# A change to a kernel

A Trainium2 kernel in Tile for eight cores. Each change is traced through the code before it is run; then its result is given, and at the end why.

## The inputs

From the reference program:

~~~python
D_MODEL = 1024
BATCH = 1
SEQ = 256
DEPTH = 2
HEAD_DIM = 64
A_HEADS = 4
IDX_HEADS = 8
IDX_DIM = 64
DSA_TOPK_MAX = 256
DSA_IDX_SCALE = (IDX_HEADS ** -0.5) * (IDX_DIM ** -0.5)
B_HEADS = 4
MOBA_BLOCK = 256
MOBA_TOPK = 3
MOBA_Q_CHUNK = 64
C_HEADS = 8
Q_BLOCK = 128
D_FF = 2816
ROPE_THETA = 10000.0
RMS_EPS = 1e-6
A_WIDTH = A_HEADS * HEAD_DIM
B_WIDTH = B_HEADS * HEAD_DIM
C_WIDTH = C_HEADS * HEAD_DIM
MIX_WIDTH = A_WIDTH + B_WIDTH + C_WIDTH
IN_SIZES = (A_WIDTH, HEAD_DIM, HEAD_DIM, IDX_HEADS * IDX_DIM, IDX_DIM, IDX_HEADS,
            B_WIDTH, B_WIDTH, B_WIDTH,
            C_WIDTH, C_WIDTH, C_WIDTH, C_HEADS, C_WIDTH)
IN_WIDTH = sum(IN_SIZES)
kernel_name = "hybrid_dsa_moba_fox_macaron"
_drawn_inputs = setup_float32
def setup_float32(seed: int = 0) -> dict:
    key = jax.random.key(0)
    ks = jax.random.split(key, 24)
    def w(k, shape, fan_in):
        return jax.random.normal(k, shape, jnp.float32) * (fan_in ** -0.5)
    def gain(k, shape):
        return 1.0 + 0.05 * jax.random.normal(k, shape, jnp.float32)
    return {
        "x": jax.random.normal(ks[0], (BATCH, SEQ, D_MODEL), jnp.float32),
        "ffn1_norm": gain(ks[1], (DEPTH, D_MODEL)),
        "ffn1_w_gate": w(ks[2], (DEPTH, D_MODEL, D_FF), D_MODEL),
        "ffn1_w_up": w(ks[3], (DEPTH, D_MODEL, D_FF), D_MODEL),
        "ffn1_w_down": w(ks[4], (DEPTH, D_FF, D_MODEL), D_FF),
        "mix_norm": gain(ks[5], (DEPTH, D_MODEL)),
        "w_in": w(ks[6], (DEPTH, D_MODEL, IN_WIDTH), D_MODEL),
        "forget_bias": jax.random.uniform(ks[7], (DEPTH, C_HEADS), jnp.float32, 1.0, 4.0),
        "a_q_norm": gain(ks[8], (DEPTH, HEAD_DIM)),
        "a_k_norm": gain(ks[9], (DEPTH, HEAD_DIM)),
        "b_q_norm": gain(ks[10], (DEPTH, HEAD_DIM)),
        "b_k_norm": gain(ks[11], (DEPTH, HEAD_DIM)),
        "c_q_norm": gain(ks[12], (DEPTH, HEAD_DIM)),
        "c_k_norm": gain(ks[13], (DEPTH, HEAD_DIM)),
        "w_out": w(ks[14], (DEPTH, MIX_WIDTH, D_MODEL), MIX_WIDTH),
        "ffn2_norm": gain(ks[15], (DEPTH, D_MODEL)),
        "ffn2_w_gate": w(ks[16], (DEPTH, D_MODEL, D_FF), D_MODEL),
        "ffn2_w_up": w(ks[17], (DEPTH, D_MODEL, D_FF), D_MODEL),
        "ffn2_w_down": w(ks[18], (DEPTH, D_FF, D_MODEL), D_FF),
    }
def setup_float32(seed=0):
    import zlib
    import numpy as np
    out = dict(_drawn_inputs(seed))
    spreads = {}
    factors = {'a_q_norm': 6.051,
     'a_k_norm': 5.381,
     'b_q_norm': 6.539,
     'b_k_norm': 7.018,
     'c_q_norm': 6.051,
     'c_k_norm': 5.632}
    for name, (base, spread) in spreads.items():
        noise = np.random.default_rng([zlib.crc32(name.encode()), seed]).standard_normal(out[name].shape)
        drawn = base * np.exp(spread * noise) if base else spread * noise
        out[name] = __import__('jax').numpy.asarray(drawn.astype(out[name].dtype))
    for name, factor in factors.items():
        out[name] = (out[name] * factor).astype(out[name].dtype)
    return out
def setup_inputs():
    return {k: jnp.asarray(v).astype(jnp.bfloat16) for k, v in setup_float32(0).items()}
~~~

## The kernel

This version passes the check below.

~~~python
import numpy as np
from concourse import mybir
import concourse.bass as bass
AF = mybir.ActivationFunctionType
ALU = mybir.AluOpType
AX = mybir.AxisListType
BF = mybir.dt.bfloat16
F32 = mybir.dt.float32
I32 = mybir.dt.int32
ALL = ("core_a", "core_b", "hbm")
RG = [list(range(8))]
NEG = -1.0e30
L = 2
MT = [(0, 128), (128, 128), (256, 96)]
ORDER = ()
def input_shard_spec():
    return {
        "ffn1_w_gate": (None, None, ALL),
        "ffn1_w_up": (None, None, ALL),
        "ffn1_w_down": (None, ALL, None),
        "ffn2_w_gate": (None, None, ALL),
        "ffn2_w_up": (None, None, ALL),
        "ffn2_w_down": (None, ALL, None),
        "forget_bias": (None, ALL),
    }
def kernel(tc, ins, outs):
    nc = tc.nc
    S = nc.sync
    inv = 1.0 / (10000.0 ** (np.arange(0, 64, 2, dtype=np.float32) / 64))
    ang = np.arange(256, dtype=np.float32)[:, None] * inv[None, :]
    cs, sn = np.cos(ang), np.sin(ang)
    rope_np = np.concatenate([cs, cs, -sn, sn], axis=1).astype(np.float32)
    rope_d = nc.inline_tensor(rope_np, name="rope_tab")
    row = np.arange(128)
    own = 128 * (row // 16 % 2)[None, :] + 16 * np.arange(8)[:, None] + (row % 16)[None, :]
    own_d = nc.inline_tensor(np.concatenate([rope_np[own], own[..., None].astype(np.float32)], axis=-1), name="own_tab")
    id_d = nc.inline_tensor(np.concatenate([np.eye(128), np.tile(np.eye(32), (4, 4))], axis=1).astype(np.float32),
                            name="ident_tab")
    SYNC = mybir.DependencyInfo(mybir.DependencyClass.Sync, mybir.DependencyReason.DATA)
    clk = dict(pe=0.0, dve=0.0, act=0.0, pool=0.0)
    class Task:
        def __init__(self, gen, t, name):
            self.gen, self.t, self.nxt, self.name, self.kids = gen, t, None, name, 0
    cur = [None]
    class Eng:
        def __init__(self, eng, kind):
            self.eng, self.kind = eng, kind
        def __getattr__(self, name):
            f = getattr(self.eng, name)
            def call(*a, **kw):
                out = a[0] if a else kw["out"]
                n = 1
                for d in out.shape[1:]:
                    n *= d
                if self.kind == "pe":
                    rhs = a[2] if name == "matmul" else a[1]
                    c = 0.015 + n * (0.00168 if rhs.dtype == F32 else 0.00042)
                    if name == "transpose":
                        c = 0.015 + n * (0.00168 if rhs.dtype == F32 else 0.00042)
                    if kw.get("tile_position") is not None:
                        c = max(c / 4, 0.017)
                elif self.kind == "dve":
                    if name in ("reduce_sum", "reduce_max", "max"):
                        n = 1
                        for d in a[1].shape[1:]:
                            n *= d
                    c = 0.07 + n * 0.00105
                elif self.kind == "act":
                    c = 0.1 + n * 0.00075
                else:
                    c = 0.1 + n * 0.002
                task = cur[0]
                same = task.eng == self.kind if hasattr(task, "eng") else False
                start = max(clk[self.kind], 0.0 if same and self.kind == "pe" else task.t)
                clk[self.kind] = start + c
                task.t = max(task.t, start + c + (0.06 if self.kind == "pe" else 0.12))
                task.eng = self.kind
                return f(*a, **kw)
            return call
    V, A, G, T = (Eng(e, k) for e, k in ((nc.vector, "dve"), (nc.scalar, "act"), (nc.gpsimd, "pool"), (nc.tensor, "pe")))
    def wire(us):
        task = cur[0]
        start = max(clk["pool"], task.t)
        clk["pool"] = start + 0.2
        task.t = start + us
        task.eng = "pool"
    def drive(gens):
        tasks = {g[2]: Task(*g) for g in gens}
        events, blocked, waiting = {}, {}, {}
        order = (c for name, n in ORDER for c in [name] * n)
        while tasks:
            name = next(order, None)
            if name is None:
                name = min(tasks, key=lambda n: (max(tasks[n].t - 0.4, clk.get(tasks[n].nxt, 0.0)), n))
            k = cur[0] = tasks[name]
            try:
                r = next(k.gen)
            except StopIteration:
                del tasks[name]
                continue
            k.nxt = None
            if isinstance(r, str):
                k.nxt = r
            elif r and r[0] == "set":
                events[r[1]] = k.t
                for n in [n for n, key in blocked.items() if key == r[1]]:
                    del blocked[n]
                    q = waiting.pop(n)
                    q.t = max(q.t, k.t)
                    tasks[n] = q
            elif r and r[0] == "wait":
                if r[1] in events:
                    k.t = max(k.t, events[r[1]])
                else:
                    blocked[name] = r[1]
                    waiting[name] = tasks.pop(name)
            elif r:
                kid = f"{name}.{k.kids}"
                k.kids += 1
                tasks[kid] = Task(r[1], k.t, kid)
        assert not blocked
    with tc.sbuf_pool(name="const", bufs=1) as cp, \
            tc.sbuf_pool(name="wts", bufs=1) as wp, tc.sbuf_pool(name="ffw", bufs=3) as fp, \
            tc.sbuf_pool(name="work", bufs=2) as kp, tc.sbuf_pool(name="work1", bufs=1) as k1, \
            tc.psum_pool(name="ps", bufs=2) as pp, tc.manual_schedule():
        def ps(name, tag):
            return pp.tile([128, 512], F32, name=name, tag=tag)
        def psb(name, tag):
            return pp.tile([128, 1024], BF, name=name, tag=tag)
        loads = []
        def load(out, in_, depth=0, **kw):
            i = S.dma_start(out=out, in_=in_, **kw)
            if depth and len(loads) >= depth:
                tc.add_manual_dep(i.ins, loads[-depth].ins.name, SYNC, reason="pace the weight loads")
            loads.append(i)
        idr = cp.tile([128, 256], F32, name="idr")
        nc.scalar.dma_start(out=idr[:], in_=id_d[:, :])
        pid = S.partition_id()
        xt = cp.tile([32, 1024], BF, name="xt")
        for t in range(2):
            load(xt[16 * t:16 * t + 16], ins["x"][0, bass.ds(pid * 16 + 128 * t, 16), :])
        idf, rep = idr[:, 0:128], idr[:, 128:256]
        gr = cp.tile([80, 128], BF, name="gr")
        nc.vector.memset(gr[:], 1.0)
        for i, n in enumerate(("ffn1_norm", "mix_norm", "ffn2_norm")):
            nc.scalar.dma_start(out=gr[32 + 16 * i:48 + 16 * i, :], in_=ins[n].rearrange("l (k p) -> (l k) p", p=128))
        for i, n in enumerate(("c_q_norm", "c_k_norm")):
            nc.scalar.dma_start(out=gr[2 * i:2 * i + 2, 0:64], in_=ins[n][:, :])
        idb = cp.tile([128, 128], BF, name="idb")
        onesf = cp.tile([128, 128], F32, name="onesf")
        ffw = {}
        def load_ffn(l, f, depth):
            wg = fp.tile([128, 8, 352], BF, name="wg")
            wu = fp.tile([128, 8, 352], BF, name="wu")
            wd = fp.tile([128, 3, 1024], BF, name="wd")
            for h in range(4):
                ks = slice(2 * h, 2 * h + 2)
                load(wg[:, ks], ins[f"ffn{f}_w_gate"][l].rearrange("(k p) n -> p k n", p=128)[:, ks], depth)
                load(wu[:, ks], ins[f"ffn{f}_w_up"][l].rearrange("(k p) n -> p k n", p=128)[:, ks], depth)
            for m, (o, n) in enumerate(MT):
                load(wd[0:n, m], ins[f"ffn{f}_w_down"][l, o:o + n], depth)
            ffw[l, f] = (wg, wu, wd)
        mxw = {}
        def load_mix(l, depth):
            wi = ins["w_in"][l].rearrange("(k p) n -> p k n", p=128)
            wa = wp.tile([128, 8, 968], BF, name=f"wa{l}")
            wc = wp.tile([128, 8, 257], BF, name=f"wc{l}")
            wb = wp.tile([128, 8, 160], BF, name=f"wb{l}")
            for h in range(8):
                load(wa[:, h], wi[:, h, 0:968], depth)
            if l == 0:
                load(rope[:], rope_d[:, :].rearrange("(t p) n -> p t n", p=128), depth)
                for i, n in enumerate(("a_q_norm", "a_k_norm", "b_q_norm", "b_k_norm")):
                    load(gb[:, i], ins[n][:, :].partition_broadcast(128), depth + 3)
                load(fb[:], ins["forget_bias"][:, 0].partition_broadcast(128), depth + 3, allow_slow_non_contiguous=True)
            for i, base in enumerate((1736, 2248, 2760, 3280)):
                load(wc[:, :, 64 * i:64 * i + 64], wi[:, :, bass.ds(pid * 64 + base, 64)], depth)
            load(wc[:, :, 256:257], wi[:, :, bass.ds(pid + 3272, 1)], depth, allow_slow_non_contiguous=True)
            load(wb[:, :, 0:64], wi[:, :, bass.ds((pid // 2) * 64 + 968, 64)], depth)
            load(wb[:, :, 64:128], wi[:, :, bass.ds((pid // 2) * 64 + 1224, 64)], depth)
            load(wb[:, :, 128:160], wi[:, :, bass.ds(pid * 32 + 1480, 32)], depth)
            woa = wp.tile([128, 2, 1024], BF, name=f"woa{l}")
            wob = wp.tile([96, 1024], BF, name=f"wob{l}")
            load(wob[0:64], ins["w_out"][l, bass.ds(pid * 64 + 512, 64), :], depth)
            load(wob[64:96], ins["w_out"][l, bass.ds(pid * 32 + 256, 32), :], depth)
            for a in range(2):
                load(woa[:, a], ins["w_out"][l, 128 * a:128 * a + 128], depth)
            mxw[l] = (wa, wc, wb, woa, wob)
        load_ffn(0, 1, 0)
        rope = cp.tile([128, 2, 128], F32, name="rope")
        ownt = cp.tile([128, 129], F32, name="ownt")
        load(ownt[:], own_d[bass.ds(pid, 1)].rearrange("o p n -> (o p) n"))
        gb = cp.tile([128, 4, 2, 64], BF, name="gb")
        fb = cp.tile([128, 2], BF, name="fb")
        rope = cp.tile([128, 2, 128], F32, name="rope")
        load_mix(0, 3)
        load_ffn(0, 2, 2)
        load_ffn(1, 1, 2)
        load_mix(1, 2)
        load_ffn(1, 2, 2)
        fbf = cp.tile([128, 2], F32, name="fbf")
        eps = cp.tile([128, 1], F32, name="eps")
        gT = cp.tile([128, 80], F32, name="gT")
        tri = cp.tile([128, 256], F32, name="tri")
        cdb = cp.tile([128, 128], BF, name="cdb")
        kid = cp.tile([128, 256], F32, name="kid")
        caus = cp.tile([128, 256], F32, name="caus")
        hs = [None, None]
        def first():
            nc.scalar.preload_act_table_set("natural_log_exp_and_others")
            V.memset(onesf[:], 1.0)
            V.memset(eps[:], 1e-6)
            V.tensor_copy(idb[:], idf)
            px = psb("px", "a0")
            for k in range(8):
                T.transpose(px[:, 32 * k:32 * k + 32], xt[:, 128 * k:128 * k + 128], idb[0:32, 0:32])
            pg = psb("pg", "c0")
            T.transpose(pg[:, 0:80], gr[:], idb[0:80, 0:80])
            A.copy(gT[:], pg[:, 0:80])
            hs[0] = hs[1] = px
        def constants():
            G.memset(tri[:], -8.0)
            G.affine_select(out=tri[:], in_=tri[:], compare_op=ALU.is_ge, fill=0.0, base=0, pattern=[[1, 256]],
                            channel_multiplier=-1)
            G.memset(cdb[:], 0.0)
            G.affine_select(out=cdb[:], in_=cdb[:], compare_op=ALU.is_ge, fill=NEG, base=0, pattern=[[-1, 128]],
                            channel_multiplier=1)
            G.iota(kid[:], pattern=[[1, 256]], base=0, channel_multiplier=0, allow_small_or_imprecise_dtypes=True)
            yield
            cur[0].t += 16.0
            yield
            V.tensor_copy(fbf[:], fb[:])
            V.tensor_scalar(caus[:], kid[:], ownt[:, 128:129], NEG, ALU.is_gt, ALU.mult)
        def rsqrt(x, scale, n, nm):
            y = k1.tile([128, n], F32, name=f"ry{nm}")
            A.activation(y[:], x, AF.Ln, bias=eps[:], scale=scale)
            A.activation(y[:], y[:], AF.Exp, scale=-0.5)
            return y
        def sigmoid(dst, src):
            A.activation(dst, src, AF.Exp, scale=-1.0)
            A.activation(dst, dst, AF.Ln, bias=1.0)
            A.activation(dst, dst, AF.Exp, scale=-1.0)
        def norm_gather(t, gi, H, mix, res, early=None):
            h = hs[t]
            sq = k1.tile([128, 8, 16], F32, name=f"sq{t}")
            V.tensor_tensor(sq[:], h[:], h[:], ALU.mult)
            sr = k1.tile([128, 16], F32, name=f"sr{t}")
            V.reduce_sum(sr[:], sq[:].rearrange("p k t -> p t k"), axis=AX.X)
            hg = k1.tile([128, 8, 16], F32, name=f"hg{t}")
            V.tensor_tensor(hg[:], h[:], gT[:, 32 + gi * 8:40 + gi * 8].unsqueeze(2).to_broadcast([128, 8, 16]), ALU.mult)
            yield "pe"
            pq = ps("pq", f"a{t}")
            T.matmul(pq[:, 0:16], onesf[:], sr[:], start=True, stop=True)
            yield "act"
            rs = rsqrt(pq[:, 0:16], 1.0 / 1024, 16, f"n{t}")
            yield "dve"
            um = k1.tile([128, H, 8, 16], BF, name=f"um{t}")
            rsb = rs[:].unsqueeze(1).to_broadcast([128, 8, 16])
            V.tensor_tensor(hg[:], hg[:], rsb, ALU.mult)
            V.tensor_copy(um[:, 0], hg[:])
            if H == 2:
                V.tensor_tensor(um[:, 1], hg[:], um[:, 0], ALU.subtract)
            res.append(um)
            if early:
                yield "spawn", early()
                yield
            umv = um[:].rearrange("p h k t -> p (h k) t")
            ut = k1.tile([128, H * 1024], BF, name=f"ut{t}")
            if mix:
                dst, pat = ut[:].rearrange("p (k r t) -> p k r t", k=8 * H, r=8), "R p k t -> S p k R t"
            else:
                dst, pat = ut[:].rearrange("p (r k t) -> p r k t", k=8 * H, r=8), "R p k t -> S p R k t"
            parts = [slice(8 * e, 8 * e + 8) for e in range(H)]
            part = (lambda e: dst[:, parts[e]]) if mix else (lambda e: dst[:, :, parts[e]])
            with tc.collective(replica_groups=RG, shared_outs=[dst], sems=H, stream=f"s{t}") as cc:
                for e in range(H):
                    inc = cc.remote_dma_broadcast_einops(part(e), umv[:, parts[e]], remote_sem=cc.sems[e], repeat=pat)
                    cc.wait_inc(cc.sems[e], inc, acquire=[part(e)])
            wire(2.2)
            res.append(dst)
            yield "pe"
        def send(t, b, y, z, zs, key):
            with tc.collective(replica_groups=RG, shared_outs=[z[:, b]], sems=1, stream=f"s{t}{b}") as cc:
                (r,) = cc.sems
                inc = cc.remote_dma_broadcast_einops(
                    z[:, b], y[:, b].rearrange("p s k t -> p s (k t)"), remote_sem=r, rearrange="R p S f -> S p R f")
                cc.wait_inc(r, inc, acquire=[z[:, b]])
            wire(2.0)
            yield "dve"
            V.reduce_sum(zs[:, 64 * b:64 * b + 64], z[:, b].rearrange("p r f -> p f r"), axis=AX.X)
            yield "set", (key, b)
        def halves(t, DT):
            return (k1.tile([128, 2, 8, 4, 16], DT, name=f"y{t}"), k1.tile([128, 2, 8, 64], DT, name=f"z{t}"),
                    k1.tile([128, 128], F32, name=f"zs{t}"))
        def evac(y, py, b):
            A.copy(y[:, b].rearrange("p s k t -> p k s t"),
                   py[:].rearrange("p (k s t) -> p k s t", k=4, s=8))
        def ffn(l, f, t):
            wg, wu, wd = ffw[l, f]
            H = 1 if (l, f) == (1, 2) else 2
            res = []
            yield from norm_gather(t, (0 if f == 1 else 4) + l, H, False, res)
            ut = res[1]
            act = k1.tile([128, 3, H, 128], BF, name=f"act{t}")
            for m, (o, n) in enumerate(MT):
                if m == 2:
                    yield "wait", (l, f, t, 0)
                    yield "pe"
                pgu = ps("pgu", f"a{t}")
                for e in range(H):
                    for w, c in ((wg, 0), (wu, 128)):
                        for k in range(8):
                            T.matmul(pgu[0:n, c:c + 128], w[:, k, o:o + n], ut[:, :, 8 * e + k, :],
                                     start=(k + e + c == 0), stop=(k == 7 and e == H - 1), skip_group_check=True)
                    yield "pe"
                sg = kp.tile([128, 128], F32, name=f"sg{t}")
                def post(m=m, n=n, sg=sg, pgu=pgu):
                    sigmoid(sg[0:n], pgu[0:n, 0:128])
                    yield "dve"
                    V.tensor_tensor(sg[0:n], sg[0:n], pgu[0:n, 0:128], ALU.mult)
                    if H == 1:
                        V.tensor_tensor(act[0:n, m, 0], sg[0:n], pgu[0:n, 128:256], ALU.mult)
                    else:
                        V.tensor_tensor(sg[0:n], sg[0:n], pgu[0:n, 128:256], ALU.mult)
                        yield "act"
                        A.copy(act[0:n, m, 0], sg[0:n])
                        yield "dve"
                        V.tensor_tensor(act[0:n, m, 1], sg[0:n], act[0:n, m, 0], ALU.subtract)
                    yield "set", (l, f, t, m)
                yield "spawn", post()
            DT = F32 if H == 2 else BF
            y, z, zs = halves(t, DT)
            pys = [ps("py", f"c{t}") for _ in range(2)]
            for m, (o, n) in enumerate(MT):
                yield "wait", (l, f, t, m)
                yield "pe"
                for b in range(2):
                    for jj in range(4):
                        j = 4 * b + jj
                        for e in range(H):
                            T.matmul(pys[b][:, 128 * jj:128 * jj + 128], wd[0:n, m, 128 * j:128 * j + 128],
                                     act[0:n, m, e, :], start=(m + e + jj == 0), stop=(m == 2 and e == H - 1),
                                     skip_group_check=True)
                    if m == 2:
                        evac(y, pys[b], b)
                        yield "spawn", send(t, b, y, z, zs, (l, f, t))
                    yield "pe"
            for b in range(2):
                yield "wait", ((l, f, t), b)
            yield "dve"
            hn = kp.tile([128, 8, 16], F32, name=f"h{t}")
            V.scalar_tensor_tensor(hn[:], zs[:].rearrange("p (k t) -> p k t", k=8), 0.5, hs[t][:], ALU.mult, ALU.add)
            hs[t] = hn
        def rope_ap(dst, src, tab, n, nm):
            cosb = tab[:, 0:64].unsqueeze(1).to_broadcast([128, n, 64])
            s1 = tab[:, 64:96].unsqueeze(1).to_broadcast([128, n, 32])
            s2 = tab[:, 96:128].unsqueeze(1).to_broadcast([128, n, 32])
            tmp = k1.tile([128, n, 64], F32, name=f"rt{nm}")
            V.tensor_tensor(tmp[:, :, 0:32], src[:, :, 32:64], s1, ALU.mult)
            V.tensor_tensor(tmp[:, :, 32:64], src[:, :, 0:32], s2, ALU.mult)
            V.tensor_tensor(dst, src, cosb, ALU.mult)
            V.tensor_tensor(dst, dst, tmp[:], ALU.add)
        def softmax_rows(src, n, nm, PD, res):
            mx = k1.tile([128, 1], F32, name=f"mx{nm}")
            V.reduce_max(mx[:], src, axis=AX.X)
            V.tensor_scalar(mx[:], mx[:], -0.125, None, ALU.mult)
            yield "act"
            p = k1.tile([128, 256], PD, name=f"p{nm}")
            sm = k1.tile([128, 1], F32, name=f"sm{nm}")
            A.activation(p[:, 0:n], src, AF.Exp, bias=mx[:], scale=0.125, accum_out=sm[:])
            yield "dve"
            r = k1.tile([128, 1], F32, name=f"r{nm}")
            V.reciprocal(r[:], sm[:])
            res += [p, r]
        def path_a(l):
            wa, wc, wb, woa, wob = mxw[l]
            H = 2 - l
            PD = F32 if l == 0 else BF
            idp = idf if l == 0 else idb[:]
            umd, avb, aT = (sts[l][k] for k in ("umd", "avb", "aT"))
            yield "wait", (l, 0, "a")
            yield "wait", (l, 1, "um")
            yield "pe"
            po = ps("po", "a0")
            for cb, cn, o in ((384, 128, 0), (0, 64, 128), (960, 2, 192)):
                for k in range(16):
                    for j in range(4):
                        T.matmul(po[32 * j:32 * j + 32, o:o + cn], umd[:, k].rearrange("p d t -> p (d t)"),
                                 wa[:, k % 8, cb + cn * j:cb + cn * j + cn], start=(k == 0), stop=(k == 15),
                                 tile_position=(0, 32 * j))
                yield "pe"
            yield "act"
            so = k1.tile([128, 200], F32, name="so")
            sqo = k1.tile([128, 64], F32, name="sqo")
            mso = k1.tile([128, 1], F32, name="mso")
            A.activation(sqo[:], po[:, 128:192], AF.Square, accum_out=mso[:])
            rso = rsqrt(mso[:], 1.0 / 64, 1, "o")
            A.copy(so[:, 64:192], po[:, 0:128])
            A.copy(so[:, 192:194], po[:, 192:194])
            yield "dve"
            V.scalar_tensor_tensor(so[:, 0:64], po[:, 128:192], rso[:], gb[:, 0, l, :], ALU.mult, ALU.mult)
            ro = k1.tile([128, 3, 64], F32, name="ro")
            rope_ap(ro[:], so[:, 0:192].rearrange("p (n d) -> p n d", n=3), ownt[:, 0:128], 3, "o")
            yield "pe"
            pto = ps("pto", "a0")
            T.transpose(pto[:, 0:128], ro[:, 0:2, :].rearrange("p n d -> p (n d)"), idf)
            T.transpose(pto[:, 128:256], ro[:, 1:3, :].rearrange("p n d -> p (n d)"), idf)
            yield "act"
            oT = k1.tile([128, 2, 128], F32, name="oT")
            A.copy(oT[:], pto[:, 0:256].rearrange("p (a b) -> p a b", a=2))
            yield "wait", (l, 1, "a")
            yield "pe"
            rl = k1.tile([128, 2, 256], F32, name="rl")
            pis = []
            for e in range(2):
                pis.append(ps("pi", "a0"))
                T.matmul(pis[e][:, 0:256], oT[64:128, e, :], aT[64:128, :], start=True, stop=True)
            yield "dve"
            for e in range(2):
                V.tensor_scalar(rl[:, e, :], pis[e][:, 0:256], 0.0, so[:, 192 + e:193 + e], ALU.max, ALU.mult)
            psc = ps("psc", "a0")
            for e in range(2):
                T.matmul(psc[:, 0:256], rep, rl[:, e, :], start=(e == 0), stop=(e == 1))
            pas = ps("pas", "a0")
            T.matmul(pas[:, 0:256], oT[0:64, 0, :], aT[0:64, :], start=True, stop=True)
            yield "dve"
            wk = k1.tile([128, 256], F32, name="wk")
            V.tensor_tensor(wk[:], psc[:, 0:256], caus[:], ALU.add)
            sc = k1.tile([128, 256], F32, name="sc")
            m8 = k1.tile([128, 8], F32, name="m8")
            for r in range(8):
                V.max(m8[:], wk[:])
                V.match_replace(wk[:], m8[:], wk[:], -3.0e38)
                if r == 0:
                    V.tensor_tensor(sc[:], pas[:, 0:256], caus[:], ALU.add)
                yield "dve"
            V.tensor_scalar(wk[:], wk[:], -2.9e38, NEG, ALU.is_gt, ALU.mult)
            V.tensor_tensor(sc[:], sc[:], wk[:], ALU.add)
            res = []
            yield from softmax_rows(sc[:], 256, "a", PD, res)
            pA, rA = res
            V.tensor_scalar(pA[:], pA[:], rA[:], None, ALU.mult)
            yield "pe"
            pat = ps("pat", "a0") if l == 0 else psb("pat", "a0")
            for kt in range(2):
                T.transpose(pat[:, 128 * kt:128 * kt + 128], pA[:, 128 * kt:128 * kt + 128], idp)
            yield "act"
            paT = k1.tile([128, 2, 128], PD, name="paT")
            A.copy(paT[:], pat[:, 0:256].rearrange("p (a b) -> p a b", a=2))
            yield "pe"
            poa = ps("poa", "a0")
            for e in range(2):
                for kt in range(2):
                    rhs = paT[:, kt, :].rearrange("p (a e q) -> p e a q", a=2, e=2)[:, e]
                    T.matmul(poa[64 * e:64 * e + 64, 0:64], avb[:, kt, :], rhs, start=(kt == 0), stop=(kt == 1))
            yield "dve"
            oaT = k1.tile([128, H, 2, 32], BF, name="oaT")
            poav = poa[:, 0:64].rearrange("p (a q) -> p a q", a=2)
            V.tensor_copy(oaT[:, 0], poav)
            if H == 2:
                V.tensor_tensor(oaT[:, 1], poav, oaT[:, 0], ALU.subtract)
            yield "pe"
            pya = ps("pya", "a0")
            for j in range(8):
                for a in range(2):
                    for e in range(H):
                        T.matmul(pya[:, 32 * j:32 * j + 32], woa[:, a, 128 * j:128 * j + 128], oaT[:, e, a, :],
                                 start=(a + e == 0), stop=(a == 1 and e == H - 1))
            yield "dve"
            for t in range(2):
                hm = k1.tile([128, 8, 16], F32, name=f"hm{t}")
                V.tensor_tensor(hm[:], hs[t][:], pya[:, 0:256].rearrange("p (k t q) -> p t k q", k=8, t=2)[:, t], ALU.add)
                sts[l]["hm", t] = hm
                yield "set", (l, t, "A")
        def mixer(l, t):
            wa, wc, wb, woa, wob = mxw[l]
            H = 2 - l
            PD = F32 if l == 0 else BF
            idp = idf if l == 0 else idb[:]
            n = 128 * (t + 1)
            nt = t + 1
            qs = slice(128 * t, 128 * t + 128)
            if t == 0:
                sts[l] = dict(avb=k1.tile([128, 2, 64], PD, name="avb"), aT=k1.tile([128, 256], F32, name="aT"),
                              kT=k1.tile([128, 256], F32, name="kT"), vb=k1.tile([128, 2, 96], PD, name="vb"),
                              lfb=k1.tile([128, 2, 128], F32, name="lfb"),
                              umd=k1.tile([128, 16, 2, 16], BF, name="umd"))
                yield "set", (l, "start")
                yield "spawn", path_a(l)
            else:
                yield "wait", (l, "start")
            st = sts[l]
            avb, aT, kT, vb, lfb = (st[k] for k in ("avb", "aT", "kT", "vb", "lfb"))
            gres = []
            def ust(k):
                return gres[1][:, k, :, :].rearrange("p r t -> p (r t)")
            def own():
                A.copy(st["umd"][:, :, t, :], gres[0][:].rearrange("p h k t -> p (h k) t"))
                yield "set", (l, t, "um")
            def keys():
                pa = ps("pa", f"a{t}")
                for (c0, cn, o) in ((896, 64, 0), (256, 128, 64)):
                    for k in range(16):
                        T.matmul(pa[:, o:o + cn], ust(k), wa[:, k % 8, c0:c0 + cn], start=(k == 0), stop=(k == 15))
                    yield "pe"
                yield "act"
                sqa = k1.tile([128, 64], F32, name=f"sqa{t}")
                msa = k1.tile([128, 1], F32, name=f"msa{t}")
                A.activation(sqa[:], pa[:, 64:128], AF.Square, accum_out=msa[:])
                rsa = rsqrt(msa[:], 1.0 / 64, 1, f"a{t}")
                sa = k1.tile([128, 2, 64], F32, name=f"sa{t}")
                A.copy(sa[:, 1, :], pa[:, 0:64])
                A.copy(avb[:, t, :], pa[:, 128:192])
                yield "dve"
                V.scalar_tensor_tensor(sa[:, 0, :], pa[:, 64:128], rsa[:], gb[:, 1, l, :], ALU.mult, ALU.mult)
                ra = k1.tile([128, 2, 64], F32, name=f"ra{t}")
                rope_ap(ra[:], sa[:], rope[:, t, :], 2, f"a{t}")
                yield "pe"
                pta = ps("pta", f"a{t}")
                T.transpose(pta[:, 0:128], ra[:].rearrange("p n d -> p (n d)"), idf)
                yield "act"
                A.copy(aT[:, qs], pta[:, 0:128])
                yield "set", (l, t, "a")
            yield from norm_gather(t, 2 + l, 2, True, gres, own)
            yield "spawn", keys()
            yield "pe"
            P = ps("pbc", f"c{t}")
            for k in range(16):
                T.matmul(P[:, 0:257], ust(k), wc[:, k % 8, :], start=(k == 0), stop=(k == 15))
                if k == 7:
                    yield "pe"
            yield "pe"
            for k in range(16):
                T.matmul(P[:, 272:432], ust(k), wb[:, k % 8, :], start=(k == 0), stop=(k == 15))
            yield "act"
            sqb = k1.tile([128, 64], F32, name=f"sqb{t}")
            ms4 = k1.tile([128, 4], F32, name=f"ms4{t}")
            srcs = (P[:, 0:64], P[:, 272:336], P[:, 64:128], P[:, 336:400])
            for i in range(4):
                A.activation(sqb[:], srcs[i], AF.Square, accum_out=ms4[:, i:i + 1])
            yield "act"
            rs4 = rsqrt(ms4[:], 1.0 / 64, 4, f"b{t}")
            qk = k1.tile([128, 4, 64], F32, name=f"qk{t}")
            for i in (0, 2):
                A.activation(qk[:, i, :], srcs[i], AF.Identity, scale=rs4[:, i:i + 1])
            sig = k1.tile([128, 64], F32, name=f"sig{t}")
            def gates():
                f2 = k1.tile([128, 3], F32, name=f"f2{t}")
                V.tensor_scalar(f2[:, 0:1], P[:, 256:257], fbf[:, l:l + 1], None, ALU.add)
                yield "act"
                A.activation(f2[:, 1:2], f2[:, 0:1], AF.Abs)
                A.activation(f2[:, 1:2], f2[:, 1:2], AF.Exp, scale=-1.0)
                A.activation(f2[:, 1:2], f2[:, 1:2], AF.Ln, bias=1.0)
                yield "dve"
                V.tensor_scalar(f2[:, 2:3], f2[:, 0:1], 0.0, f2[:, 1:2], ALU.min, ALU.subtract)
                V.tensor_copy(lfb[:, t], f2[:, 2:3].to_broadcast([128, 128]))
                yield "act"
                A.copy(vb[:, t, 0:64], P[:, 128:192])
                A.copy(vb[:, t, 64:96], P[:, 400:432])
                sigmoid(sig[:], P[:, 192:256])
                yield "set", (l, t, "g")
            yield "spawn", gates()
            yield "dve"
            bt = k1.tile([128, 2, 64], F32, name=f"bt{t}")
            for i, gi in ((1, 2), (3, 3)):
                V.scalar_tensor_tensor(bt[:, i // 2, :], srcs[i], rs4[:, i:i + 1], gb[:, gi, l, :], ALU.mult, ALU.mult)
            rope_ap(qk[:, 1:4:2, :], bt[:], rope[:, t, :], 2, f"b{t}")
            yield "pe"
            ptq = ps("ptq", f"c{t}")
            T.transpose(ptq[:, 0:128], qk[:, 0:2, :].rearrange("p n d -> p (n d)"), idf)
            T.transpose(ptq[:, 128:256], qk[:, 2:4, :].rearrange("p n d -> p (n d)"), idf)
            yield "act"
            qT = k1.tile([128, 128], F32, name=f"qT{t}")
            A.activation(qT[:], ptq[:, 0:128], AF.Identity, scale=gT[:, l:l + 1])
            A.activation(kT[:, qs], ptq[:, 128:256], AF.Identity, scale=gT[:, 2 + l:3 + l])
            yield "wait", (l, t, "g")
            yield "set", (l, t, "c")
            if t == 1:
                yield "wait", (l, 0, "c")
                yield "pe"
            yield "pe"
            pbs = ps("pbs", f"c{t}")
            T.matmul(pbs[:, 0:n], qT[64:128], kT[64:128, 0:n], start=True, stop=False)
            T.matmul(pbs[:, qs], idb[:], cdb[:], start=False, stop=True)
            pcs = ps("pcs", f"c{t}")
            T.matmul(pcs[:, 0:n], qT[0:64], kT[0:64, 0:n], start=True, stop=False)
            T.matmul(pcs[:, 0:n], lfb[:, 0, :], tri[:, 0:n], start=False, stop=False)
            if t == 1:
                T.matmul(pcs[:, 128:256], lfb[:, 1, :], tri[:, 0:128], start=False, stop=False)
            T.matmul(pcs[:, qs], idb[:], cdb[:], start=False, stop=True)
            yield
            res = []
            sB, sC = softmax_rows(pbs[:, 0:n], n, f"b{t}", PD, res), softmax_rows(pcs[:, 0:n], n, f"c{t}", PD, res)
            for _ in range(3):
                for g in (sB, sC):
                    next(g, None)
                yield "pe"
            pB, rB, pC, rC = res
            ptp = ps("ptp", f"c{t}") if l == 0 else psb("ptp", f"c{t}")
            for kt in range(nt):
                T.transpose(ptp[:, 256 + 128 * kt:384 + 128 * kt], pB[:, 128 * kt:128 * kt + 128], idp)
                T.transpose(ptp[:, 128 * kt:128 * kt + 128], pC[:, 128 * kt:128 * kt + 128], idp)
            yield "act"
            pT = k1.tile([128, 2, 256], PD, name=f"pT{t}")
            A.copy(pT[:, :, 0:n], ptp[:, 0:512].rearrange("p (a b) -> p a b", a=2)[:, :, 0:n])
            yield "pe"
            pov = ps("pov", f"c{t}")
            for i, (c0, c1) in enumerate(((0, 64), (64, 96))):
                for kt in range(nt):
                    T.matmul(pov[:, c0:c1], pT[:, i, 128 * kt:128 * kt + 128], vb[:, kt, c0:c1], start=(kt == 0), stop=(kt == t))
            yield "dve"
            o = k1.tile([128, 96], PD, name=f"o96{t}")
            V.scalar_tensor_tensor(o[:, 0:64], pov[:, 0:64], rC[:], sig[:], ALU.mult, ALU.mult)
            V.tensor_scalar(o[:, 64:96], pov[:, 64:96], rB[:], None, ALU.mult)
            yield "pe"
            pot = ps("pot", f"c{t}") if l == 0 else psb("pot", f"c{t}")
            T.transpose(pot[0:96, 0:128], o[:], idp)
            yield "act"
            obcT = k1.tile([96, H, 128], BF, name=f"obcT{t}")
            A.copy(obcT[:, 0], pot[0:96, 0:128])
            yield "dve"
            if H == 2:
                V.tensor_tensor(obcT[:, 1], pot[0:96, 0:128], obcT[:, 0], ALU.subtract)
                yield "pe"
            DT = F32 if H == 2 else BF
            y, z, zs = halves(t, DT)
            for b in range(2):
                py = ps("py", f"c{t}")
                for jj in range(4):
                    j = 4 * b + jj
                    for e in range(H):
                        T.matmul(py[:, 128 * jj:128 * jj + 128], wob[:, 128 * j:128 * j + 128], obcT[:, e],
                                 start=(e == 0), stop=(e == H - 1))
                evac(y, py, b)
                yield "spawn", send(t, b, y, z, zs, (l, t))
                yield "pe"
            for b in range(2):
                yield "wait", ((l, t), b)
            yield "wait", (l, t, "A")
            yield "dve"
            hn = kp.tile([128, 8, 16], F32, name=f"h{t}")
            V.tensor_tensor(hn[:], st["hm", t][:], zs[:].rearrange("p (k t) -> p k t", k=8), ALU.add)
            hs[t] = hn
        def output(t):
            hb = k1.tile([128, 8, 16], BF, name=f"hb{t}")
            V.tensor_copy(hb[:], hs[t][:])
            yield "pe"
            pf = psb("pf", f"a{t}")
            for k in range(8):
                T.transpose(pf[0:16, 128 * k:128 * k + 128], hb[:, k, :], idb[:])
            yield "dve"
            hm = k1.tile([16, 1024], BF, name=f"hr{t}")
            V.tensor_copy(hm[:, 0:512], pf[0:16, 0:512])
            A.copy(hm[:, 512:1024], pf[0:16, 512:1024])
            every = k1.tile([128, 1024], BF, name=f"ut{t}")
            with tc.collective(replica_groups=RG, shared_outs=[every[:]], sems=1, stream=f"s{t}") as cc:
                (r,) = cc.sems
                inc = cc.remote_dma_broadcast_einops(every[:], hm[:], remote_sem=r, repeat="R p f -> S (R p) f")
                cc.wait_inc(r, inc, acquire=[every[:]])
            wire(2.0)
            S.dma_start(out=outs[0][0, 128 * t:128 * t + 128, :], in_=every[:])
            yield "dve"
        def chain(t):
            h = k1.tile([128, 8, 16], F32, name=f"h{t}_0")
            V.tensor_copy(h[:], hs[t][:, 0:256].rearrange("p (k t q) -> p t k q", k=8, t=2)[:, t])
            hs[t] = h
            yield
            for l in range(L):
                yield from ffn(l, 1, t)
                if l and not t:
                    yield "wait", (l - 1, "mixed")
                yield from mixer(l, t)
                if t:
                    yield "set", (l, "mixed")
                yield from ffn(l, 2, t)
            yield from output(t)
        sts = [None, None]
        cur[0] = Task(None, 0.0, "-")
        first()
        now = cur[0].t
        drive([(chain(0), now, "0"), (chain(1), now, "1"), (constants(), now + 9.0, "2")])
~~~

## The check

Each version is built for the chip and then run in the instruction-level simulator with its race detector on. The run must end, and the outputs must be finite and agree with the reference within bounds. A version can fail by a data race, a semaphore race, a deadlock, NaN or inf, wrong values, a read of memory that it has not written, or a refusal by the build. The simulator fills memory that was never written with NaN and refuses most reads of bytes that still belong to an earlier tile. Tile gives a tile its slot at its first write; tiles of one tag take their slots in the order in which the code first writes them, while other ready work may be reordered; a deadlock over slots is found when the kernel is built.

## Change 1, to the kernel above

~~~diff
--- before.py
+++ after.py
@@ -152,14 +152,16 @@
         def load_ffn(l, f, depth):
             wg = fp.tile([128, 8, 352], BF, name="wg")
             wu = fp.tile([128, 8, 352], BF, name="wu")
-            wd = fp.tile([128, 3, 1024], BF, name="wd")
             for h in range(4):
                 ks = slice(2 * h, 2 * h + 2)
                 load(wg[:, ks], ins[f"ffn{f}_w_gate"][l].rearrange("(k p) n -> p k n", p=128)[:, ks], depth)
                 load(wu[:, ks], ins[f"ffn{f}_w_up"][l].rearrange("(k p) n -> p k n", p=128)[:, ks], depth)
+            ffw[l, f] = (wg, wu)
+        def load_down(l, f, depth):
+            wd = fp.tile([128, 3, 1024], BF, name="wd")
             for m, (o, n) in enumerate(MT):
                 load(wd[0:n, m], ins[f"ffn{f}_w_down"][l, o:o + n], depth)
-            ffw[l, f] = (wg, wu, wd)
+            ffw[l, f] += (wd,)
         mxw = {}
         def load_mix(l, depth):
             wi = ins["w_in"][l].rearrange("(k p) n -> p k n", p=128)
@@ -189,15 +191,20 @@
         load_ffn(0, 1, 0)
         rope = cp.tile([128, 2, 128], F32, name="rope")
         ownt = cp.tile([128, 129], F32, name="ownt")
-        load(ownt[:], own_d[bass.ds(pid, 1)].rearrange("o p n -> (o p) n"))
         gb = cp.tile([128, 4, 2, 64], BF, name="gb")
         fb = cp.tile([128, 2], BF, name="fb")
         rope = cp.tile([128, 2, 128], F32, name="rope")
-        load_mix(0, 3)
-        load_ffn(0, 2, 2)
-        load_ffn(1, 1, 2)
-        load_mix(1, 2)
-        load_ffn(1, 2, 2)
+        triggers = []
+        def load_rest():
+            load(ownt[:], own_d[bass.ds(pid, 1)].rearrange("o p n -> (o p) n"))
+            tc.add_manual_dep(loads[-1].ins, triggers[0], SYNC, reason="the first all-gather comes first")
+            load_down(0, 1, 0)
+            load_mix(0, 3)
+            for l, f in ((0, 2), (1, 1), (1, 2)):
+                if (l, f) == (1, 2):
+                    load_mix(1, 2)
+                load_ffn(l, f, 2)
+                load_down(l, f, 2)
         fbf = cp.tile([128, 2], F32, name="fbf")
         eps = cp.tile([128, 1], F32, name="eps")
         gT = cp.tile([128, 80], F32, name="gT")
@@ -219,6 +226,10 @@
             A.copy(gT[:], pg[:, 0:80])
             hs[0] = hs[1] = px
         def constants():
+            for t in range(2):
+                yield "wait", ("gathered", t)
+            load_rest()
+            yield "set", "loaded"
             G.memset(tri[:], -8.0)
             G.affine_select(out=tri[:], in_=tri[:], compare_op=ALU.is_ge, fill=0.0, base=0, pattern=[[1, 256]],
                             channel_multiplier=-1)
@@ -231,6 +242,7 @@
             yield
             V.tensor_copy(fbf[:], fb[:])
             V.tensor_scalar(caus[:], kid[:], ownt[:, 128:129], NEG, ALU.is_gt, ALU.mult)
+            yield "set", "constants"
         def rsqrt(x, scale, n, nm):
             y = k1.tile([128, n], F32, name=f"ry{nm}")
             A.activation(y[:], x, AF.Ln, bias=eps[:], scale=scale)
@@ -276,6 +288,8 @@
                 for e in range(H):
                     inc = cc.remote_dma_broadcast_einops(part(e), umv[:, parts[e]], remote_sem=cc.sems[e], repeat=pat)
                     cc.wait_inc(cc.sems[e], inc, acquire=[part(e)])
+                if len(triggers) < 2:
+                    triggers.append(cc.last_trigger.ins.name)
             wire(2.2)
             res.append(dst)
             yield "pe"
@@ -296,11 +310,15 @@
             A.copy(y[:, b].rearrange("p s k t -> p k s t"),
                    py[:].rearrange("p (k s t) -> p k s t", k=4, s=8))
         def ffn(l, f, t):
-            wg, wu, wd = ffw[l, f]
             H = 1 if (l, f) == (1, 2) else 2
             res = []
             yield from norm_gather(t, (0 if f == 1 else 4) + l, H, False, res)
             ut = res[1]
+            if (l, f) == (0, 1):
+                yield "set", ("gathered", t)
+                yield "wait", "loaded"
+                yield "pe"
+            wg, wu, wd = ffw[l, f]
             act = k1.tile([128, 3, H, 128], BF, name=f"act{t}")
             for m, (o, n) in enumerate(MT):
                 if m == 2:
@@ -486,6 +504,7 @@
                               lfb=k1.tile([128, 2, 128], F32, name="lfb"),
                               umd=k1.tile([128, 16, 2, 16], BF, name="umd"))
                 yield "set", (l, "start")
+                yield "wait", "constants"
                 yield "spawn", path_a(l)
             else:
                 yield "wait", (l, "start")
~~~

### Trace

1. Hunks, in order.
 - `load_ffn` loses the `wd` tile and stores a pair. `load_down` writes `wd` (pool `fp`, 3 slots) and appends it to the tuple.
 - The top-level loads after `load_ffn(0, 1, 0)` move into `load_rest`. It adds a manual dependency from the `ownt` load to `triggers[0]`.
 - `constants` waits for two "gathered" events, calls `load_rest`, and sets "loaded"; at its end it sets "constants".
 - `norm_gather` records `cc.last_trigger.ins.name` for the first two collectives.
 - `ffn` unpacks `ffw[l, f]` after the gather. For (0, 1) it sets "gathered" and waits for "loaded".
 - `mixer` with t=0 waits for "constants" before it spawns `path_a`.
 - No shape, PSUM tag or collective semaphore count changes.

2. Names. `ffw[l, f] += (wd,)` is an item assignment, so `ffw` stays the closure's dict. `load_ffn(0, 1, 0)` leaves (wg, wu) there, and `load_down(0, 1, 0)` makes it three. The unpack `wg, wu, wd = ffw[l, f]` now follows the wait for "loaded", and for later pairs it follows it too, since one `load_rest` fills all four keys. `mixer` and `path_a` read `mxw[l]` only after `ffn(0, 1)`. `rope` is bound twice, as before, and `load_mix` writes the second binding, which `rope_ap` reads. Every tile is named before `load_rest` runs. No name is missing.

3. Can the driver lock up? The tasks are "0", "1" and "2". Task "2" waits on ("gathered", 0) then ("gathered", 1). Each chain sets its event right after its own gather, then waits on "loaded". Neither chain needs the other or "2" before its "gathered". If both chains block before "2" first runs (it starts at now + 9), `tasks` still holds "2", both keys are in `events`, and it goes straight through. If "2" blocks first, the `set` branch pops it from `waiting`. Its `set "loaded"` frees both chains through the list over `blocked`. It then needs two bare yields and sets "constants". Chain 0 reaches that wait with "2" live or finished; for l=1 the event exists. So `assert not blocked` holds.

4. Are the `G` constants written in code before they are read? After "loaded", "2" and both chains stand at the same t=T with `nxt` None. The name tie lets "0" and "1" step first, but they only yield "pe" and then write matmuls, which pushes their keys up. "2" then writes `tri`, `cdb` and `kid` in a single step, long before any mixer.

5. What about `fbf` and `caus`? "2" adds about 3.1 for its five Pool operations and 16.0, so `V.tensor_copy(fbf[:], fb[:])` is written at key about T+19. `caus` is read by `path_a`, which is spawned only after "constants": closed outright. `fbf` is read in `gates` by both chains. Chain 0 passes the wait before its `norm_gather`. Chain 1 does not wait: its only guard is `("start")`, which chain 0 sets before waiting for "constants". So this is a question of driver time.
 For chain 1, ffn (0, 1) has 3 × 32 up/gate matmuls and 48 down matmuls, each 0.015 + 128 × 0.00042 = 0.069, so about 9.9 on PE. Chain 0 spends the same on the same PE clock and wins name ties, so the PE clock is near T+20 when chain 1 ends. Then come evacuation, the 2.0 wire and `reduce_sum` (about 3.5), `norm_gather` with 2.2 of wire (about 5), and 16 matmuls of 257 columns plus 16 of 160 (about 3). `gates` falls near T+30. Even with PE entirely to itself, chain 1 would reach it at about T+21, and it cannot pass "start" before chain 0 finishes its own ffn. The `fbf` write comes earlier in the code in every such ordering.

6. Slots of `fp`. Each tag gets tiles in the order (0,1), (0,2), (1,1), (1,2). The fourth `wg` takes slot 0, which is freed when the (0, 1) matmuls finish. Those are written later in the code, on PE, but so they are in the old version, and release follows all accessors. Does PE need anything behind that blocked SP load? What lies behind it on SP is the rest of the (1, 2) loads and the output DMA. `load_mix(1, 2)` comes before `load_ffn(1, 2, 2)` in the loop. The (0, 1) matmuls need `wg`, `wu` and the gather; the (0, 1) `wd` is loaded right after `ownt`. No cycle.

7. The manual dependency. `ownt`'s load waits for `triggers[0]`, a string name of an instruction written earlier, the same form as `loads[-depth].ins.name`. SP issues later loads behind it. Does the trigger need any of them? The gather reads `um`, from `xt`, `gT`, `onesf` and `eps`; `xt` is loaded on SP ahead, `gr` and `idr` on the scalar queue. Pool work ahead of the trigger holds nothing that reads a late load, since all of `constants` now follows both gathers. Peers run the same program, so their gathers are equally free of the late loads. `triggers` has two entries when `load_rest` runs, because both "gathered" events follow the append. `cc.last_trigger` is builder code not printed; nothing visible contradicts it, and the Trainium skill does not say.

8. DVE stall. `fbf` now waits on `fb`, deep in the list, and later VectorE work queues behind it, the engine being strict FIFO as the skill's TensorE page states. Every SP load up to `fb` is a first use of its slot, so none waits on VectorE for its slot. The pacing dependencies look back at earlier loads only, through `loads[-depth]`. A delay, no cycle.

9. PSUM tags. `px` sits in an a0 slot and is read by both chains' first `V.tensor_copy`. Chain 0's first `pgu` takes that slot; chain 0 now waits for gathered 1, which follows chain 1's copy, so the reader is written earlier. Third `pgu` of a chain: `yield "wait", (l, f, t, 0)` has the first one's readers written. `path_a` still starts with a wait for (l, 0, "a"), after `pa` is read, so the order on a0 is kept.

10. Data ordering. `wd`, `wa`, `ownt`, `rope`, `gb` and `fb` all have their writes traced before their reads, so Tile sees true read-after-write pairs and puts in the waits. DMA completion waits come from those, not from SP order. Only partitions 0:n of each `wd` block are read, as loaded.

11. Weighing. No fault was found that the printed lines make certain. The riskiest access is chain 1's read of `fbf` without an event; the 16.0 delay against a shared PE clock near T+20 closes it. The remaining doubt is the unprinted `cc.last_trigger`. The forecast is that the version passes.

Verdict before the run: it passes the check (chance of passing: 83 in 100).

### Result

The version passed the check.

## Why change 1 passed

A near version read memory that it had not written, or went out of bounds:

~~~text
concourse.bass_interp.WorkerFailure: Worker process crashed during simulation: 2 (exit code 1), 3 (exit code 1), 4 (exit code 1), 5 (exit code 1), 6 (exit code 1), 7 (exit code 1), 8 (exit code 1)
Worker 2 raised RuntimeError: Attempt to read data for sbuf tensor fbf_248 (id: 37) accessed memory that's uninitialized
(The other workers' errors are in this exception's `raised`, and on stderr.)
~~~

From that version to this one (the hunks that bear on the fault; 5 others are left out):

~~~diff
--- before.py
+++ after.py
@@ -13,63 +13,5 @@
 L = 2
 MT = [(0, 128), (128, 128), (256, 96)]
-ORDER = (
-    ("0", 1), ("1", 1), ("0", 1), ("1", 1), ("0", 3), ("1", 3), ("0", 3), ("0.0", 1), ("0", 1), ("0.0", 1), ("0", 1),
-    ("0.0", 2), ("0", 4), ("0.1", 1), ("0.0", 1), ("0.1", 1), ("0", 1), ("0.1", 2), ("0", 4), ("0.2", 1), ("0.1", 1),
-    ("0", 1), ("0.2", 1), ("0", 4), ("0.2", 3), ("0", 3), ("1", 1), ("0.3", 1), ("0", 2), ("2", 1), ("1", 1),
-    ("0.4", 1), ("0", 1), ("0.3", 1), ("0", 1), ("1", 1), ("1.0", 1), ("1", 1), ("0.3", 1), ("0", 1), ("1.0", 1),
-    ("1", 1), ("1.0", 1), ("2", 1), ("1.0", 2), ("1", 4), ("1.1", 2), ("1", 1), ("0.4", 1), ("1.1", 1), ("1", 1),
-    ("1.2", 1), ("1", 3), ("1.1", 1), ("0", 2), ("0.4", 1), ("1.1", 1), ("0", 2), ("0.5", 1), ("1", 4), ("1.2", 1),
-    ("0", 2), ("1", 1), ("1.2", 1), ("0", 1), ("1", 1), ("1.2", 1), ("0", 2), ("0.6", 1), ("1", 2), ("1.2", 1),
-    ("0.6", 1), ("1.3", 1), ("1", 4), ("0", 1), ("0.7", 1), ("0", 1), ("1.4", 1), ("1.3", 1), ("0.7", 1), ("1.3", 1),
-    ("1", 1), ("0", 1), ("1.4", 1), ("1", 2), ("0.7", 2), ("1.4", 1), ("0", 1), ("1", 1), ("0.7", 1), ("0", 1),
-    ("1", 2), ("0.7", 1), ("0", 1), ("1", 1), ("0.7", 1), ("1.5", 1), ("1", 2), ("0.5", 1), ("0.7", 1), ("0", 1),
-    ("0.5", 2), ("1.5", 1), ("0.8", 1), ("0", 2), ("2", 1), ("0.8", 1), ("0.5", 1), ("1", 1), ("1.6", 1), ("1", 1),
-    ("0.5", 1), ("0.8", 2), ("0.5", 1), ("1.6", 1), ("0.5", 1), ("0.8", 1), ("1.6", 1), ("1", 1), ("1.6", 1),
-    ("0.5", 1), ("1", 1), ("0", 1), ("1.6", 1), ("0", 1), ("1", 1), ("0", 2), ("0.5", 1), ("1", 1), ("1.6", 1),
-    ("0", 1), ("0.5", 1), ("1.6", 1), ("0", 1), ("1", 1), ("0.5", 2), ("1.6", 1), ("0.5", 1), ("1", 1), ("1.7", 1),
-    ("1", 1), ("1.7", 1), ("0", 2), ("1", 1), ("0.5", 1), ("0", 1), ("1", 1), ("0", 2), ("1.7", 1), ("0.5", 1),
-    ("1.7", 1), ("0", 1), ("0.5", 1), ("0", 1), ("1.7", 1), ("1", 3), ("0", 1), ("1", 2), ("0", 1), ("0.5", 2),
-    ("0", 1), ("1", 1), ("0.9", 1), ("0", 2), ("0.5", 1), ("1", 1), ("0.10", 1), ("0", 2), ("0.5", 1), ("1", 1),
-    ("0.5", 1), ("1", 1), ("0.10", 1), ("1", 1), ("0.5", 1), ("0.10", 1), ("1", 1), ("0.9", 1), ("0.5", 2),
-    ("0.9", 1), ("0", 2), ("1", 1), ("0.5", 2), ("1", 2), ("0.5", 1), ("1", 2), ("0.5", 2), ("1.8", 1), ("1", 2),
-    ("0.5", 1), ("0", 2), ("0.5", 1), ("1", 2), ("1.9", 1), ("1.8", 1), ("0", 2), ("0.5", 1), ("0", 1), ("1", 1),
-    ("1.8", 1), ("1.9", 1), ("1", 3), ("1.9", 1), ("1", 3), ("0", 1), ("1", 1), ("0", 2), ("0.11", 1), ("0", 1),
-    ("0.11", 1), ("0", 1), ("0.11", 2), ("0", 1), ("0.12", 1), ("0", 3), ("0.11", 1), ("0.12", 1), ("0", 1),
-    ("0.12", 2), ("0", 1), ("0.12", 1), ("0.13", 1), ("0", 4), ("0.13", 1), ("0", 3), ("0.13", 1), ("0", 1),
-    ("0.13", 1), ("0", 3), ("0.13", 1), ("1", 1), ("0", 1), ("0.14", 1), ("0", 1), ("1", 1), ("0.15", 1), ("0", 2),
-    ("0.14", 1), ("1", 2), ("1.10", 1), ("0", 1), ("0.14", 1), ("1.10", 1), ("1", 1), ("0.15", 1), ("1.10", 1),
-    ("1", 1), ("1.11", 1), ("1", 1), ("1.10", 1), ("0.15", 1), ("0", 2), ("1", 2), ("1.10", 1), ("1", 1), ("1.11", 3),
-    ("0", 2), ("1", 1), ("1.12", 1), ("1", 3), ("1.11", 1), ("0", 1), ("1", 4), ("1.12", 1), ("1", 1), ("1.12", 2),
-    ("1", 1), ("1.12", 1), ("1", 4), ("1.13", 1), ("0", 1), ("1.14", 1), ("1", 2), ("0", 1), ("1.13", 1), ("1", 1),
-    ("0", 1), ("1.13", 1), ("0.16", 1), ("0", 1), ("1.14", 1), ("0.16", 1), ("1", 1), ("1.14", 1), ("0", 1), ("1", 1),
-    ("0.16", 1), ("0", 1), ("0.17", 1), ("0", 1), ("0.16", 1), ("1", 2), ("0.17", 1), ("0", 2), ("0.16", 1), ("1", 1),
-    ("0.17", 1), ("0", 1), ("0.17", 2), ("0", 4), ("0.18", 1), ("0", 1), ("0.18", 1), ("0", 4), ("0.18", 2), ("0", 3),
-    ("0.18", 1), ("1", 1), ("0", 1), ("0.19", 1), ("0", 1), ("1", 1), ("0", 1), ("0.20", 1), ("0", 1), ("0.19", 1),
-    ("1", 2), ("1.15", 1), ("0", 1), ("0.19", 1), ("1.15", 1), ("1", 1), ("0.20", 1), ("1.15", 1), ("1", 1),
-    ("1.16", 1), ("1", 1), ("1.15", 1), ("0", 2), ("0.20", 1), ("1", 2), ("1.15", 1), ("0", 2), ("0.21", 1), ("0", 1),
-    ("1", 1), ("1.16", 2), ("1", 4), ("1.16", 1), ("1.17", 1), ("0", 1), ("1.16", 1), ("1", 1), ("0", 1), ("1.17", 1),
-    ("1", 3), ("0", 1), ("1.17", 1), ("1", 1), ("1.17", 1), ("1", 1), ("0.22", 1), ("0", 2), ("1.17", 1), ("1", 2),
-    ("0.22", 1), ("1.18", 1), ("1", 2), ("1.19", 1), ("0", 1), ("0.23", 1), ("0", 1), ("1", 2), ("0.23", 1),
-    ("1.18", 1), ("1", 1), ("1.18", 1), ("0.23", 2), ("0", 1), ("1.19", 1), ("1", 2), ("1.19", 1), ("0", 1), ("1", 1),
-    ("0.23", 1), ("0", 1), ("1", 2), ("0.23", 2), ("1", 1), ("0", 1), ("0.21", 1), ("0.23", 1), ("1", 2), ("1.20", 1),
-    ("0", 1), ("0.21", 2), ("1.20", 1), ("0.24", 1), ("0", 2), ("0.21", 1), ("0.24", 1), ("0.21", 1), ("0.24", 2),
-    ("0.21", 1), ("1", 1), ("1.21", 1), ("1", 1), ("1.21", 1), ("0.21", 1), ("0.24", 1), ("1.21", 1), ("1", 1),
-    ("1.21", 1), ("0.21", 1), ("1", 1), ("1.21", 1), ("1", 1), ("1.21", 1), ("1", 1), ("0.21", 1), ("0", 1),
-    ("1.21", 1), ("0.21", 1), ("1.21", 1), ("0", 1), ("0.21", 2), ("1", 1), ("0", 2), ("0.21", 1), ("1.22", 1),
-    ("1", 2), ("1.22", 1), ("0", 1), ("0.21", 1), ("0", 1), ("1", 2), ("0.21", 1), ("0", 2), ("0.21", 1), ("0", 2),
-    ("1.22", 1), ("0", 1), ("0.21", 1), ("1.22", 1), ("0", 1), ("0.21", 1), ("0", 2), ("1.22", 1), ("1", 5), ("0", 1),
-    ("0.21", 2), ("1", 1), ("0", 2), ("0.25", 1), ("0", 2), ("0.21", 1), ("1", 1), ("0.26", 1), ("0.21", 1), ("1", 1),
-    ("0.21", 1), ("0.25", 1), ("1", 2), ("0.21", 1), ("0", 1), ("0.25", 1), ("1", 1), ("0.26", 1), ("0.21", 2),
-    ("1", 1), ("0", 1), ("0.21", 1), ("0.26", 1), ("0.21", 1), ("1", 1), ("0.21", 1), ("1", 2), ("0.21", 1), ("0", 2),
-    ("0.21", 1), ("1", 2), ("1.23", 1), ("0", 1), ("0.21", 1), ("0", 1), ("1.24", 1), ("1", 2), ("0", 1), ("1.23", 1),
-    ("1", 1), ("1.23", 1), ("1.24", 1), ("1", 3), ("1.24", 1), ("1", 1), ("0", 1), ("1", 2), ("0", 1), ("0.27", 1),
-    ("0", 1), ("1", 1), ("0", 1), ("0.28", 1), ("0", 1), ("0.27", 2), ("0", 2), ("0.28", 1), ("0", 1), ("0.29", 1),
-    ("0", 7), ("0.28", 1), ("0", 1), ("0.29", 1), ("0", 1), ("1", 1), ("0", 1), ("0.29", 1), ("0", 1), ("1", 2),
-    ("1.25", 1), ("0.30", 1), ("0", 1), ("1", 2), ("0", 1), ("1.26", 1), ("1.25", 1), ("1", 2), ("0", 1), ("0.31", 1),
-    ("1.25", 1), ("1", 1), ("1.27", 1), ("1", 3), ("0.30", 1), ("1", 2), ("0", 1), ("1.26", 1), ("0.30", 1), ("0", 1),
-    ("1.27", 1), ("1", 4), ("1.26", 1), ("0.31", 1), ("1", 2), ("1.27", 1), ("1.28", 1), ("1", 2), ("0", 2),
-    ("0.31", 1), ("0", 1), ("1", 1), ("1.29", 1), ("1", 1), ("0", 1), ("1.28", 2), ("1", 1), ("1.29", 1), ("1", 2),
-    ("1.29", 1), ("1", 1), ("0", 1), ("1", 2),
-)
+ORDER = ()
 def input_shard_spec():
     return {
@@ -290,4 +243,5 @@
             V.tensor_copy(fbf[:], fb[:])
             V.tensor_scalar(caus[:], kid[:], ownt[:, 128:129], NEG, ALU.is_gt, ALU.mult)
+            yield "set", "constants"
         def rsqrt(x, scale, n, nm):
             y = k1.tile([128, n], F32, name=f"ry{nm}")
@@ -545,4 +505,5 @@
                               umd=k1.tile([128, 16, 2, 16], BF, name="umd"))
                 yield "set", (l, "start")
+                yield "wait", "constants"
                 yield "spawn", path_a(l)
             else:
~~~

The easiest break is `fbf`. `constants` writes it in its last step, `V.tensor_copy(fbf[:], fb[:])`, and `gates` reads it in its first, the `V.tensor_scalar` with `fbf[:, l:l + 1]`. Tile takes its data dependencies from code order, so the copy must be written before either read.

The near version drives the tasks by a printed `ORDER`. Counting spawns of chain 0: three `post`, two `send`, `path_a`, `own`, `keys`, then `gates`, which is "0.8". The list has `("0.8", 1), ("0", 2), ("2", 1)`, and that is the third step of "2", the one that copies `fbf`: the near version's `constants` has only the two bare yields of the kernel above before the copy (after the `ORDER` lines, its hunk headers differ by 11 lines there, the sum of change 1's first three hunks). So the read is written before its only writer, which fits "fbf_248 ... accessed memory that's uninitialized"; the message does not name the reading instruction, but only `gates` reads `fbf`, and chain 1's `gates`, "1.7", first steps after that step of "2", so the reader is "0.8".

Here `ORDER = ()` lets the time keys choose, and `yield "wait", "constants"` holds chain 0 until the copy stands in the code. Chain 1 waits only for `(l, "start")`, so the key keeps it right: "2" returns near T+18.7 (T being when "loaded" is set), while chain 1 reaches `gates` past T+20. The kernel before change 1 had no event for `fbf` and relied on the keys alone. A chip would run the near version's read before the write too (not run).

The trace in hindsight. Step 5 decided it: it singled out `fbf`, saw that chain 1 has no event, and closed it by the 16.0 delay against the chain's own work. Recounted, the five Pool operations give about 3.15, ffn (0, 1) 144 matmuls of 0.069 or about 9.9, and chain 1 alone needs about T+24, so its T+21 was cautious. Step 7 rested on `cc.last_trigger`, which is not printed; the pass shows that it yields a usable name in the build and simulator. The pass also settles the `fp` slot question of step 6 for the build.

To carry over. When a generator-driven kernel moves the writing of a constant or its loads, check for every reader whether an event or only the driver's time key puts the write earlier in the code. With a fixed step list, count spawned task numbers to place the read and the write.
